# A change to a kernel

A Trainium2 kernel in raw Bass. Each change is traced through the code before it is run; then its result is given, and at the end why.

## The inputs

From the reference program:

~~~python
D_MODEL = 1024
BATCH = 1
SEQ = 512
DEPTH = 1
HEAD_DIM = 64
DIFF_HEADS = 4
DIFF_VDIM = 2 * HEAD_DIM
DIFF_WIDTH = DIFF_HEADS * DIFF_VDIM
DIL_HEADS = 4
DIL_WIDTH = DIL_HEADS * HEAD_DIM
DIL_WINDOWS = (128, 512, 2048)
DIL_DILATIONS = (1, 4, 16)
DIL_NKEYS = DIL_WINDOWS[0] // DIL_DILATIONS[0] + 1
MEM_HEADS = 4
MEM_WIDTH = MEM_HEADS * HEAD_DIM
N_MEM = 256
D_MIX = DIFF_WIDTH + DIL_WIDTH + MEM_WIDTH
C_DIFF_Q = 0
C_DIFF_K = C_DIFF_Q + DIFF_WIDTH
C_DIFF_V = C_DIFF_K + DIFF_WIDTH
C_DIL_Q = C_DIFF_V + DIFF_WIDTH
C_DIL_K = C_DIL_Q + DIL_WIDTH
C_DIL_V = C_DIL_K + DIL_WIDTH
C_MEM_Q = C_DIL_V + DIL_WIDTH
D_IN = C_MEM_Q + MEM_WIDTH
Q_BLOCK = 128
DIL_Q_BLOCK = 64
N_EXPERTS = 32
TOP_K = 4
D_FF = D_MODEL
SWIGLU_ALPHA = 1.702
SWIGLU_LIMIT = 7.0
MOE_BLOCK = 256
NORM_EPS = 1e-5
kernel_name = "hymba_diff_dilated_mem_moe_block"
_drawn_inputs = setup_inputs
def setup_inputs(seed: int = 0) -> dict:
    key = jax.random.key(seed)
    ks = jax.random.split(key, 18)
    f32 = jnp.float32
    def nrm(k, shape, scale):
        return jax.random.normal(k, shape, f32) * scale
    return {
        "x": nrm(ks[0], (BATCH, SEQ, D_MODEL), 1.0),
        "mem": nrm(ks[1], (BATCH, N_MEM, D_MODEL), 1.0),
        "attn_norm_g": 1.0 + nrm(ks[2], (DEPTH, D_MODEL), 0.02),
        "mem_norm_g": 1.0 + nrm(ks[3], (DEPTH, D_MODEL), 0.02),
        "w_in": nrm(ks[4], (DEPTH, D_MODEL, D_IN), D_MODEL ** -0.5),
        "diff_lambda_qk": nrm(ks[5], (DEPTH, 4, HEAD_DIM), 0.1),
        "diff_subln_g": 1.0 + nrm(ks[6], (DEPTH, DIFF_VDIM), 0.02),
        "w_mem_kv": nrm(ks[7], (DEPTH, D_MODEL, 2 * MEM_WIDTH), D_MODEL ** -0.5),
        "w_out": nrm(ks[8], (DEPTH, D_MIX, D_MODEL), D_MIX ** -0.5),
        "ffn_norm_g": 1.0 + nrm(ks[9], (DEPTH, D_MODEL), 0.02),
        "w_router": nrm(ks[10], (DEPTH, D_MODEL, N_EXPERTS), D_MODEL ** -0.5),
        "b_router": nrm(ks[11], (DEPTH, N_EXPERTS), 0.01),
        "w_gate_up": nrm(ks[12], (DEPTH, N_EXPERTS, D_MODEL, 2 * D_FF), D_MODEL ** -0.5),
        "b_gate_up": nrm(ks[13], (DEPTH, N_EXPERTS, 2 * D_FF), 0.01),
        "w_down": nrm(ks[14], (DEPTH, N_EXPERTS, D_FF, D_MODEL), D_FF ** -0.5),
        "b_down": nrm(ks[15], (DEPTH, N_EXPERTS, D_MODEL), 0.01),
        "final_norm_g": 1.0 + nrm(ks[16], (D_MODEL,), 0.02),
    }
def setup_inputs(seed=0):
    import zlib
    import numpy as np
    out = dict(_drawn_inputs(seed))
    spreads = {}
    factors = {'mem_norm_g': 6.366,
     'b_gate_up': 23.871,
     'b_down': 27.567,
     'final_norm_g': 8.171,
     'diff_lambda_qk': 3.029,
     'diff_subln_g': 6.07,
     'ffn_norm_g': 3.053,
     'b_router': 4.22}
    for name, (base, spread) in spreads.items():
        noise = np.random.default_rng([zlib.crc32(name.encode()), seed]).standard_normal(out[name].shape)
        drawn = base * np.exp(spread * noise) if base else spread * noise
        out[name] = __import__('jax').numpy.asarray(drawn.astype(out[name].dtype))
    for name, factor in factors.items():
        out[name] = (out[name] * factor).astype(out[name].dtype)
    return out
~~~

## The kernel

This version passes the check below. Parts that the changes do not touch are left out, as marked.

~~~python
import math
from contextlib import ExitStack
import numpy as np
import concourse.bass as bass
from concourse import mybir
F32 = mybir.dt.float32
F32R = mybir.dt.float32r
I32 = mybir.dt.int32
U32 = mybir.dt.uint32
ALU = mybir.AluOpType
ACT = mybir.ActivationFunctionType
AX_X = mybir.AxisListType.X
P = 128
D = 1024
KT = D // P
S = 512
NT = S // P
MEM = 256
DH = 64
HEADS = 4
DIL = ((128, 1), (512, 4), (2048, 16))
E = 32
TOPK = 4
# ... lines 24 to 34 left out
MAX_BLOCKS = 48
MAX_LOOPS = 46
NO_ROW = 2 * TOPK * S
C_IDENT, C_TRI, C_ONES, C_IOTA = 0, P, 2 * P, 3 * P
# ... lines 39 to 45 stand in the diff
    slopes = [2.0 ** (-8.0 * (i + 1) / 8) for i in range(8)]
    out = np.full((8, P, S), NEG, np.float32)
# ... lines 48 to 53 left out
def constants():
# ... lines 55 to 59 left out
    c[:, C_IOTA:C_IOTA + P] = p[None, :]
    for t in range(NT):
# ... lines 62 to 67 stand in the diff
    short = [[(kind, p, qb) for kind in ("dil", "mem") for p in range(2)] for qb in range(NT)]
    tasks = diff[:14] + [("mix", 0, 0), ("mix", 0, 1)] + diff[14:] + [("mix", 0, 2)]
# ... lines 70 to 73 left out
def hymba_layer(nc, x, mem, attn_norm_g, mem_norm_g, w_in, diff_lambda_qk, diff_subln_g, w_mem_kv,
                w_out, ffn_norm_g, w_router, b_router, w_gate_up, b_gate_up, w_down, b_down,
                final_norm_g, const, postab, out):
    x_rows = x.rearrange("b (t p) d -> p (b t) d", p=P)
# ... lines 78 to 83 stand in the diff
    y_tiles = y_dram.rearrange("(t p r) d -> t p r d", p=P, r=TOPK)
    def weight_columns(w, c):
        return w.rearrange("(k p) n -> p k n", p=P)[:, :, c * UC:(c + 1) * UC]
# ... lines 87 to 93 stand in the diff
            return ctx.enter_context(nc.sbuf_tensor(name, shape, dt))
        def sem(name):
            return ctx.enter_context(nc.semaphore(name))
# ... lines 97 to 99 left out
        R = sb("turned", [P, 2 * KT * S], F32R)
        F = sb("arena", [P, 15360], F32)
        cst = sb("cst", [P, N_CONST], F32)
# ... lines 103 to 107 left out
        psum = [gu_psum[:, i * 512:(i + 1) * 512] for i in range(4)]
        turn_psum = ctx.enter_context(nc.psum_tensor("turn_bank", [P, 2 * 512], F32))
        psum += [turn_psum[:, i * 512:(i + 1) * 512] for i in range(2)]
        end_psum = ctx.enter_context(nc.psum_tensor("bank", [P, 2 * 512], F32))
        psum += [end_psum[:, i * 512:(i + 1) * 512] for i in range(2)]
        pair_sc = gu_psum[:, :].rearrange("p (r j s) -> p r j s", r=2, j=2)
        last_banks = [turn_psum[:, :], gu_psum[:, 1024:2048], end_psum[:, :], gu_psum[:, 0:1024]]
        z_psum = [None] + [psum[4 + t][:, 0:E] for t in range(1, NT)]
# ... lines 116 to 121 stand in the diff
        ones = cst[:, C_ONES:C_ONES + P]
        iota = cst[:, C_IOTA:C_IOTA + P]
        g_attn, g_mem, g_ffn = (gains[:, i * KT:(i + 1) * KT] for i in range(3))
        g_mix = gains[:, 3 * KT:3 * KT + 1]
        act_hi = R[:, 0:KT * S].rearrange("p (k s) -> p k s", k=KT)
# ... lines 127 to 142 left out
        dil_v = F[:, 7168:8192].rearrange("p (t n) -> p t n", t=NT)
        mem_v = F[:, 8192:8704].rearrange("p (t n) -> p t n", t=2)
        mem_k = F[:, 8704:9216].rearrange("p (t n) -> p t n", t=2)
        pos = F[:, 9216:13312].rearrange("p (h u) -> p h u", h=8)
        probs = F[:, 13312:15360].rearrange("p (i j s) -> p i j s", i=2, j=2)
# ... lines 148 to 153 stand in the diff
        at = [9216]
        def small(n):
            at[0] += n
            assert at[0] <= 11264
            return F[:, at[0] - n:at[0]]
# ... lines 159 to 186 left out
        first_hot = F[:, 8192:8704].rearrange("p (t s) -> p t s", t=NT)
        lane_hot = [F[:, c0 + i * P:c0 + (i + 1) * P] for c0 in (8192, 13568) for i in range(8)]
        lane_four = [F[:, c0 + i * 4 * P:c0 + (i + 1) * 4 * P].rearrange("p (i s) -> p i s", i=4)
                     for c0 in (8192, 13568) for i in range(2)]
        blk_hot = F[:, 11264:13568].rearrange("p (i j b) -> p i j b", i=NT * TOPK, j=3)
# ... lines 192 to 210 stand in the diff
        g_final = F[:, 11264:12288]
        back = raw[:, 0:NT, :]
        third = [raw[:, 4 + t // 2, t % 2 * D:(t % 2 + 1) * D] for t in range(NT)]
        fourth = [F[:, d0:d0 + D] for d0 in (4096, 5120, 7168, 8192)]
        scaled = back[:, 2, D:2 * D]
        hx, lx = (R[:, i * D:(i + 1) * D].rearrange("p (k s) -> p k s", k=KT) for i in (0, 1))
        ha, la = (R[:, i * D:(i + 1) * D].rearrange("p (k s) -> p k s", k=KT) for i in (2, 3))
# ... lines 218 to 221 left out
        gains_turned, gains_ready = sem("gains_turned"), sem("gains_ready")
        const_in, gains_in, mem_in, x_in, pos_in, lam_in_s = (
            sem(n) for n in ("const_in", "gains_in", "mem_in", "x_in", "pos_in", "lam_in_s"))
        raw_in = [sem(f"raw_in{i}") for i in range(6)]
        hi_ready, lo_ready, half_used = sem("hi_ready"), sem("lo_ready"), sem("half_used")
        dve_seq = sem("dve_seq")
        squares, x_squares, last_square = sem("squares"), sem("x_squares"), sem("last_square")
        normed = sem("normed")
        turn_in, turn_hi, turn_lo = sem("turn_in"), sem("turn_hi"), sem("turn_lo")
        proj_in, proj_out = sem("proj_in"), sem("proj_out")
        lam_dots, lam_exp, lam_ready = sem("lam_dots"), sem("lam_exp"), sem("lam_ready")
        sc_ready, max_done, exp_done, prob_ready = (
            sem(n) for n in ("sc_ready", "max_done", "exp_done", "prob_ready"))
        pt_in, pt_out, mix_lo, pv_done, out_done, rows_normed = (
            sem(n) for n in ("pt_in", "pt_out", "mix_lo", "pv_done", "out_done", "rows_normed"))
        x_again, wo_in, wo_done = [sem(f"x_again{i}") for i in range(2)], sem("wo_in"), sem("wo_done")
        rows_out = sem("rows_out")
        router_in, g_row_in = sem("router_in"), sem("g_row_in")
        ht_in, ht_act, ht_dve, lg_in, z_out = (sem(n) for n in ("ht_in", "ht_act", "ht_dve", "lg_in", "z_out"))
        w_rt_ready, top_ready, gates_e = sem("w_rt_ready"), sem("top_ready"), sem("gates_e")
        first_ready, first_in, exp_in, exp_ready, past_ready = (
            sem(n) for n in ("first_ready", "first_in", "exp_in", "exp_ready", "past_ready"))
        gather_go, scatter_go = sem("gather_go"), sem("scatter_go")
        chosen_ready, rank_in, hot_ready, tab_in, tab_ready = (
            sem(n) for n in ("chosen_ready", "rank_in", "hot_ready", "tab_in", "tab_ready"))
# ... lines 247 to 252 stand in the diff
        map_ready, map_in, map_out, part_in, part_added = (
            sem(n) for n in ("map_ready", "map_in", "map_out", "part_in", "part_added"))
        gu_done, up_ready, prod_ready, sig_ready, act_ready = (
            sem(n) for n in ("gu_done", "up_ready", "prod_ready", "sig_ready", "act_ready"))
        y_free = sem("y_free")
        gu_half, up_half, prod_half, sig_half = (sem(n) for n in ("gu_half", "up_half", "prod_half", "sig_half"))
        gf_in, fin_sum, fin_out, tail_go = sem("gf_in"), sem("fin_sum"), sem("fin_out"), sem("tail_go")
        row_zero, last_hot_ready, norm_ready, scaled_ready, fin_act = (
            sem(n) for n in ("row_zero", "last_hot_ready", "norm_ready", "scaled_ready", "fin_act"))
        pair_back = [sem(f"pair_back{t}") for t in range(NT)]
        third_back = [sem(f"third_back{t}") for t in range(NT)]
        last_back = [sem(f"last_back{t}") for t in range(NT)]
        out_sent = sem("out_sent")
# ... lines 266 to 341 left out
        GU, DN = KT, KT // 2
# ... lines 343 to 346 left out
        def _(sp):
# ... lines 348 to 353 left out
            sp.dma_start(cst[:, :], const).then_inc(const_in, 16)
# ... lines 355 to 360 left out
                    sp.dma_start(pos, postab.rearrange("h p u -> p h u")).then_inc(pos_in, 16)
            sp.wait_ge(sc_ready, N_DIFF)
            sp.dma_start(F[:, 2 * D:4 * D].rearrange("p (t d) -> p t d", t=2), x_rows[:, 0:2, :]).then_inc(x_again[0], 16)
            sp.wait_ge(pt_in, turned[("mix", 0, NT - 1)] + 1)
            sp.dma_start(F[:, 0:2 * D].rearrange("p (t d) -> p t d", t=2), x_rows[:, 2:4, :]).then_inc(x_again[1], 16)
            def gate_up(e, k, i, free=None):
                if free is not None:
                    sp.wait_ge(lo_ready, free)
                sp.dma_start(raw[:, i % 6, :].rearrange("p (e n) -> p e n", e=1),
                             gu_dram[bass.ds(e, 1), :, k, :]
                             .rearrange("e p n -> p e n")).then_inc(raw_in[i % 6], 16)
            def down(e, j, i, free):
                sp.wait_ge(lo_ready, free)
                sp.dma_start(raw[:, i % 6, :].rearrange("p (k n) -> p k n", k=2),
                             dn_dram[bass.ds(e, 1), :, 2 * j:2 * j + 2, :]
                             .rearrange("e p k n -> p (e k) n")).then_inc(raw_in[i % 6], 16)
            for k in range(4):
                gate_up(0, k, k, 13 + k)
# ... lines 379 to 381 left out
            for t in (0, 2, 3):
                sp.wait_ge(normed, 6 + t + 1 + t // 3)
                sp.dma_start(h_dram[t * P:(t + 1) * P, :], xn[:, t, :]).then_inc(rows_out, 16)
# ... lines 385 to 387 left out
            gate_up(0, 4, 4)
            sp.wait_ge(exp_ready, 1)
            loops = sp.value_load(loops_i[0:1, :], min_val=E - 1, max_val=MAX_LOOPS)
            with sp.Fori(1, loops + 1) as b:
                before, e = (sp.value_load(exp_i[0:1, bass.ds(b + i, 1)], min_val=0, max_val=E - 1)
                             for i in (-1, 0))
                for k in range(GU):
                    gate_up(e, k, GU + k, b * 12 + (7 + k))
                for j in range(DN):
                    down(before, j, 2 * GU + j, b * 12 + (7 + GU + j))
            e = sp.value_load(exp_i[0:1, bass.ds(loops, 1)], min_val=0, max_val=E - 1)
            for j in range(DN):
                down(e, j, GU + j, loops * 12 + (19 + j))
            early, later = sp.snap(loops * 16 + 16), sp.snap(loops * 16 + 32)
            split = [sp.snap(loops * 12 + (23 + n)) for n in range(6)]
            sp.wait_ge(y_sent, early)
            sp.sem_inc(tail_go, 1)
            for t in range(NT):
                sp.wait_ge(lo_ready, split[t])
                sp.dma_start(back[:, t, :].rearrange("p (r d) -> p r d", r=2), y_tiles[t][:, 0:2, :]).then_inc(pair_back[t], 16)
            sp.wait_ge(lo_ready, split[5])
            sp.sem_inc(tail_go, 1)
# ... lines 410 to 423 left out
        def _(pool):
# ... lines 425 to 427 left out
            pool.dma_start(lam_in, diff_lambda_qk.to_broadcast([P, 4, DH])).then_inc(lam_in_s, 16)
            pool.wait_ge(max_done, N_DIFF)
            pool.dma_start(w_rt, w_router[0].rearrange("(k p) e -> p k e", p=P)).then_inc(router_in, 16)
            pool.dma_start(b_rt, b_router.to_broadcast([P, E])).then_inc(router_in, 16)
            pool.wait_ge(max_done, real[("dil", 1, NT - 1)] + 1)
            pool.dma_start(g_row, ffn_norm_g.to_broadcast([P, D])).then_inc(g_row_in, 16)
            pool.wait_ge(normed, 6 + 2)
            pool.dma_start(h_dram[P:2 * P, :], xn[:, 1, :]).then_inc(y_sent, 16)
            pool.wait_ge(rows_out, 16 * (NT - 1))
            pool.wait_ge(y_sent, 16)
            pool.wait_ge(xtp_done, 1)
            for g in range(2):
                for i in range(2):
# ... lines 441 to 458 stand in the diff
            pool.wait_ge(bias_ready, 2)
            pool.dma_start(bias_dram, bias).then_inc(bias_saved, 16)
            pool.tensor_copy(idx_scatter, y_row_i[:, bass.ds(loops, 1)]).then_inc(idx_ready, 1)
            pool.wait_ge(idx_ready, 2)
            pool.wait_ge(row_zero, 2)
            pool.indirect_dma_start(y_dram, bass.IndirectOffsetOnAxis(idx_scatter, 0), y_row, None,
                                    bounds_check=TOPK * S - 1, oob_is_err=False).then_inc(y_sent, 16)
            def scatter(b, n_idx):
                copied, rows, sent = pool.snap(n_idx), pool.snap(b + 2), pool.snap(b * 16 + 32)
                pool.wait_ge(y_sent, sent)
                pool.tensor_copy(idx_scatter, y_row_i[:, bass.ds(b, 1)]).then_inc(idx_ready, 1)
                pool.wait_ge(idx_ready, copied)
                pool.wait_ge(y_free, rows)
                pool.sem_inc(scatter_go, 1)
                pool.indirect_dma_start(y_dram, bass.IndirectOffsetOnAxis(idx_scatter, 0), y_row, None,
                                        bounds_check=TOPK * S - 1, oob_is_err=False).then_inc(y_sent, 16)
            def bias_of_block(b):
                e = pool.value_load(exp_i[0:1, bass.ds(b, 1)], min_val=0, max_val=E - 1)
# ... lines 477 to 493 stand in the diff
                a.wait_ge(raw_sem, value)
                if not isinstance(half, int):
# ... lines 496 to 500 left out
                a.activation(home, raw_ap, ACT.Copy).then_inc(hi_ready, 1)
            def hi_a(half):
                hi(half, split_home(half)[0], raw[:, half % 4, :], raw_in[half % 4], 16 * (half // 4 + 1))
            def turned_half(t, q, src):
# ... lines 505 to 507 left out
                a.activation(hT[:, t % 2, 4 * q:4 * q + 4, :], src.rearrange("p (k s) -> p k s", k=4),
                             ACT.Copy).then_inc(ht_act, 1)
# ... lines 510 to 514 left out
            def hi_m(i, b=None):
                half, value = 16 + i, raw_value(i)
                hi(half if b is None else (b - 1) * 12 + half, w_hi[:, half % 4, :], raw[:, i % 6, :],
                   raw_in[i % 6], value if b is None else (b - 1) * 32 + value)
# ... lines 519 to 538 left out
            def proj_evac(n, dst, width):
                wait_tile(a, n)
                a.activation(dst, psum[proj_bank(n)][:, 0:width], ACT.Copy).then_inc(proj_out, 1)
# ... lines 542 to 565 left out
            for i in range(STEPS):
# ... lines 567 to 577 left out
                if t is not None:
# ... lines 579 to 587 left out
                    else:
# ... lines 589 to 592 left out
                        a.activation(pt[:, r % 2, 0:heads, 0:n], pair_turn[:, 0:heads, 0:n], ACT.Copy).then_inc(pt_out, 1)
# ... lines 594 to 626 left out
            hi_m(3)
            def turn_x(q, n, into=hx, turned_rows=xtp_done):
# ... lines 629 to 634 stand in the diff
                             psum[6 + q][:, :].rearrange("p (k s) -> p k s", k=4), ACT.Copy).then_inc(ahi_ready, 1)
            def sigmoid(n):
# ... lines 637 to 639 left out
            def y_out(used, column, sent, bank=4):
                a.wait_ge(half_used, used)
                a.wait_ge(y_sent, sent)
                for c in range(2):
                    ins = a.activation(y_row[:, c * 512:(c + 1) * 512], psum[bank + c][:, :], ACT.Copy,
# ... lines 645 to 651 stand in the diff
                hi_m(i)
            for i in range(GU, GU + 2):
# ... lines 654 to 665 stand in the diff
                a.activation(y_row[:, c * 512:(c + 1) * 512], cst[:, 0:512], ACT.Copy, scale=0.0).then_inc(row_zero, 1)
            a.wait_ge(exp_ready, 1)
            loops = a.value_load(loops_i[0:1, :], min_val=E - 1, max_val=MAX_LOOPS)
# ... lines 669 to 689 stand in the diff
            hi_m(GU + 12, b)
            hi_m(GU + 13, b)
            turn_act(0, b + 1, hx)
            turn_act(1, b + 1, hx)
            y_out(b * 12 + (16 + GU), bass.ds(b - 1, 1), b * 16 + 16)
# ... lines 695 to 697 left out
            a.activation(gates_turned, psum[7][:, 0:P], ACT.Copy).then_inc(map_out, 1)
# ... lines 699 to 705 left out
            a.activation(x1[2], scaled, ACT.Copy, scale=nrm[:, 1, 2:3]).then_inc(fin_act, 1)
        @block.vector
        def _(v):
# ... lines 709 to 727 left out
            def lo(half, home, raw_ap):
                v.wait_ge(hi_ready, half + 1)
                v.tensor_tensor(home[1], raw_ap, home[0].bitcast(F32), ALU.subtract).then_inc(lo_ready, 1)
            def lo_a(half):
                lo(half, split_home(half), raw[:, half % 4, :])
            def lo_m(i, b=None):
                half = 16 + i
                lo(half if b is None else (b - 1) * 12 + half, (w_hi[:, half % 4, :], w_lo[:, half % 4, :]),
                   raw[:, i % 6, :])
# ... lines 737 to 743 left out
            for t in range(2):
                v.tensor_scalar(mr[:, t, :], mr[:, t, :], nrm[:, 1, t:t + 1], None, ALU.mult).then_inc(normed, 1)
            v.wait_ge(gains_turned, 1)
            link(v.tensor_copy(gains[:, :], psum[7][:, MEM:MEM + 3 * KT + 1]))
            v.tensor_scalar(g_mix, g_mix, 1.0 - LAM_INIT, None, ALU.mult).then_inc(gains_ready, 1)
            v.wait_ge(gains_ready, 1)
            lo_a(0)
            for k in range(KT):
                v.wait_ge(turn_hi, k + 1)
                v.scalar_tensor_tensor(out=mem_lo[:, k, :], in0=psum[k][:, 0:MEM], scalar=g_mem[:, k:k + 1],
                                       in1=mem_hi[:, k, :].bitcast(F32), op0=ALU.mult,
                                       op1=ALU.subtract).then_inc(turn_lo, 1)
# ... lines 756 to 760 left out
            for t in range(NT):
                v.tensor_scalar(xr[:, t, :], xr[:, t, :], nrm[:, 1, t:t + 1], None, ALU.mult).then_inc(normed, 1)
            lo_a(1)
            for k in range(KT):
# ... lines 765 to 767 left out
                v.scalar_tensor_tensor(out=act_lo[:, k, :], in0=psum[4 + k % 4][:, :], scalar=g_attn[:, k:k + 1],
                                       in1=act_hi[:, k, :].bitcast(F32), op0=ALU.mult,
                                       op1=ALU.subtract).then_inc(turn_lo, 1)
# ... lines 771 to 781 left out
            def soft(t):
# ... lines 783 to 786 left out
                if t[0] == "mem":
                    link(v.tensor_reduce(st[:, 0:2], pair_sc[:, r % 2, :, 0:n], AX_X, ALU.max))
                    v.tensor_scalar(st[:, 2:4], st[:, 0:2], -SCALE, None, ALU.mult).then_inc(max_done, 1)
# ... lines 790 to 797 left out
                v.tensor_scalar(st[:, 2:4], st[:, 0:2], -1.0, None, ALU.mult).then_inc(max_done, 1)
            def combine(t):
# ... lines 800 to 810 left out
                v.scalar_tensor_tensor(out=p1, in0=p2, scalar=st[:, 7:8], in1=p1, op0=ALU.mult,
                                       op1=ALU.add).then_inc(prob_ready, 1)
            mixes = [0]
            def finish(t):
                if t[0] == "mix":
# ... lines 816 to 820 left out
                    v.scalar_tensor_tensor(out=mix_low[t[1]][part], in0=src, scalar=g_mix if t[1] == 0 else 1.0,
                                           in1=mix_hi[t[1]][part].bitcast(F32), op0=ALU.mult,
                                           op1=ALU.subtract).then_inc(mix_lo, 1)
# ... lines 824 to 828 left out
                if kind != "diff":
                    rows = qk[:, (8 if kind == "dil" else 12) + h, qb * P:(qb + 1) * P]
                    v.tensor_tensor(rows.rearrange("p (j d) -> p j d", j=2), o[:, 0:P].rearrange("p (j d) -> p j d", j=2),
                                    stat[:, r % 8, 6:8].unsqueeze(2).to_broadcast([P, 2, DH]),
                                    ALU.mult).then_inc(out_done, 1)
# ... lines 834 to 839 left out
            def norm_heads(t):
# ... lines 841 to 843 left out
                rows = qk[:, 0:HEADS, qb * P:(qb + 1) * P]
                v.tensor_tensor(rows, rows, nrm[:, 1, qb * HEADS:(qb + 1) * HEADS].unsqueeze(2)
                                .to_broadcast([P, HEADS, P]), ALU.mult).then_inc(rows_normed, 1)
# ... lines 847 to 863 left out
            def norm_rows(t, cols=slice(0, D)):
                v.scalar_tensor_tensor(out=xn[:, t, cols], in0=x1[t][:, cols], scalar=nrm[:, 1, t:t + 1], in1=g_row[:, cols],
                                       op0=ALU.mult, op1=ALU.mult).then_inc(normed, 1)
            def add_residual(j):
# ... lines 868 to 872 left out
                v.tensor_tensor(half_row, psum[BANK["out", j]], half_row, ALU.add).then_inc(wo_done, 1)
            for i in range(ALL_STEPS):
# ... lines 875 to 905 left out
                if i == 34:
                    v.wait_ge(router_in, 32)
                    v.tensor_tensor(w_rt, w_rt, g_ffn.unsqueeze(2).to_broadcast([P, KT, E]), ALU.mult).then_inc(w_rt_ready, 1)
# ... lines 909 to 913 left out
            v.tensor_tensor(chosen_sum[:, 1, :], chosen_sum[:, 0, :], chosen[:, 2, :], ALU.add).then_inc(chosen_ready, 1)
# ... lines 915 to 920 left out
            v.tensor_scalar(ntop, top[:, :, 0], -1.0, None, ALU.mult).then_inc(top_ready, 1)
# ... lines 922 to 945 left out
            v.tensor_scalar(past_end, iota[0:E, 0:MAX_BLOCKS], end_turned, None, ALU.is_ge).then_inc(past_ready, 1)
# ... lines 947 to 967 left out
            def lane_compare(i):
                v.tensor_tensor(lane_four[i], iota.unsqueeze(1).to_broadcast([P, 4, P]),
                                loc_f[:, 4 * i:4 * i + 4].unsqueeze(2).to_broadcast([P, 4, P]),
                                ALU.is_equal).then_inc(hot_ready, 1)
            def read_table():
                v.wait_ge(tab_in, 1)
                link(v.tensor_scalar(y_row_i, tab_psum[:, 0:MAX_BLOCKS], float(NO_ROW), None, ALU.add))
# ... lines 975 to 980 stand in the diff
                link(v.tensor_copy(exp_i, exp_f))
                link(v.tensor_scalar(n_blk[:, 0:1], b_end[:, E - 1:E], 1.0, None, ALU.subtract))
                v.tensor_copy(loops_i, n_blk[:, 0:1]).then_inc(exp_ready, 1)
                v.wait_ge(exp_ready, 1)
            def split_biases():
# ... lines 986 to 991 left out
                for r0 in (E, 3 * E):
                    v.tensor_tensor(bias[r0:r0 + E, :], bias_in[r0:r0 + E, :], bias[r0:r0 + E, :].bitcast(F32),
                                    ALU.subtract).then_inc(bias_ready, 1)
            def turn_x(q, n, high=hx, low=lx):
# ... lines 996 to 1001 stand in the diff
                                high[:, 4 * q:4 * q + 4, :].bitcast(F32), ALU.subtract).then_inc(alo_ready, 1)
            def choose(into, ready, column):
                v.tensor_scalar(into, cst[:, C_ROWMOD:C_ROWMOD + 1].to_broadcast([P, P]), exp_f[:, column], None,
                                ALU.is_equal).then_inc(ready, 1)
            def clamp(n):
                v.wait_ge(gu_done, n)
# ... lines 1008 to 1010 left out
                v.scalar_tensor_tensor(out=up_t, in0=pairs[:, 0, :], scalar=LIMIT, in1=up_t, op0=ALU.min,
                                       op1=ALU.mult).then_inc(prod_ready, 1)
            def activate(n, turns):
                v.wait_ge(sig_ready, n)
                if turns is not None:
                    v.wait_ge(atp_done, turns)
                v.scalar_tensor_tensor(out=act, in0=sig_t, scalar=SIG_LIMIT, in1=up_t, op0=ALU.min,
                                       op1=ALU.mult).then_inc(act_ready, 1)
# ... lines 1019 to 1022 left out
            v.wait_ge(xtp_done, 1)
            lane_compare(0)
            turn_x(1, 2, ha, la)
            lo_m(2)
            lo_m(3)
            choose(pick, pick_ready, slice(0, 1))
# ... lines 1029 to 1034 stand in the diff
            turn_x(1, 4)
            for q, (ready, up_s, prod_s) in enumerate(((gu_half, up_half, prod_half), (gu_done, up_ready, prod_ready))):
                v.wait_ge(ready, 1)
                pairs = gu_psum[:, q * D:(q + 1) * D].rearrange("p (i two) -> p two i", two=2)
                part = up_t[:, q * 512:(q + 1) * 512]
                v.tensor_scalar(part, pairs[:, 1, :], 1.0 + LIMIT, 1.0 - LIMIT, ALU.min, ALU.max).then_inc(up_s, 1)
                v.wait_ge(up_s, 1)
# ... lines 1042 to 1071 stand in the diff
            lo_m(GU + 11, b)
# ... lines 1073 to 1080 stand in the diff
            lo_m(GU + 15, b)
            link(v.tensor_copy(last_tok, tok_i[:, bass.ds(b, 1)]))
            for t in range(NT):
                v.tensor_scalar(last_hot[:, t, :], iota, float(t * P), last_tok, ALU.add,
# ... lines 1085 to 1087 left out
            for t, r in order:
# ... lines 1089 to 1098 left out
                rows = (back[:, t, 0:D], back[:, t, D:2 * D], third[t], fourth[t], last_banks[t])[r]
                v.tensor_tensor(x1[t], x1[t], rows, ALU.add).then_inc(fin_sum, 1)
            v.wait_ge(gf_in, 80)
            v.wait_ge(fin_sum, 3 * NT + 1 + 3)
            v.tensor_tensor(scaled, x1[2], g_final, ALU.mult).then_inc(scaled_ready, 1)
            v.wait_ge(squares, 7 + NT)
            rsqrt(NT, 0, norm_ready)
            for t in (0, 1, 3):
                v.scalar_tensor_tensor(out=x1[t], in0=x1[t], scalar=nrm[:, 1, t:t + 1], in1=g_final,
                                       op0=ALU.mult, op1=ALU.mult).then_inc(fin_out, 1)
        @block.tensor
        def _(pe):
# ... lines 1111 to 1135 left out
            def project_out(j):
# ... lines 1137 to 1141 left out
                for kk in range(4):
                    rows = (slice(None), kk, slice(t * P, (t + 1) * P))
# ... lines 1144 to 1175 left out
            pe.transpose(psum[7][:, MEM:MEM + 3 * KT + 1], gain_rows, ident[0:3 * KT + 1, 0:3 * KT + 1]).then_inc(gains_turned, 1)
# ... lines 1177 to 1212 left out
            for i in range(ALL_STEPS):
                t = task(i)
                if is_real(t):
# ... lines 1216 to 1226 left out
                    for j in range(2):
                        rows = slice(j * DH, (j + 1) * DH)
# ... lines 1229 to 1307 left out
            pe.wait_ge(first_ready, 1)
            for q in range(2):
# ... lines 1310 to 1316 stand in the diff
                    pe.wait_ge(past_ready, 1)
                    pe.matmul(exp_psum, ones[0:E, :], past_end, start=True, stop=True).then_inc(exp_in, 1)
            def fill_table():
                for n in range(NT * TOPK):
                    i = (n + 4) % (NT * TOPK)
                    if n % 4 == 0:
                        pe.wait_ge(hot_ready, n // 4 + 1)
# ... lines 1324 to 1329 stand in the diff
                return half % 4
            def gate_up(k, i, b, rows=(hx, lx), between=None):
                slot = half_in(i, b)
                for c in range(4):
                    if c == 2 and between is not None:
                        between()
                    ins = three(psum[c], (rows[0][:, k, :], rows[1][:, k, :]), w_part(slot, c * 512, (c + 1) * 512),
                                first=k == 0)
                ins.then_inc(half_used, 1)
            def first_bias(q, ready):
                pe.wait_ge(pick_ready, 1)
                pe.wait_ge(bias_ready, 2)
                for c in range(2):
                    rows = slice(c * 2 * E, (c + 1) * 2 * E)
# ... lines 1344 to 1346 left out
            def gu_bias(b):
                pe.wait_ge(bias_now_in, b * 64)
                for c in range(4):
# ... lines 1350 to 1360 stand in the diff
                for k in range(KT):
                    ins = pe.transpose(psum[6 + k // 4][:, k % 4 * P:(k % 4 + 1) * P],
                                       act[:, k * P:(k + 1) * P], ident)
                ins.then_inc(atp_done, 1)
# ... lines 1365 to 1373 left out
            pe.wait_ge(xlo_ready, 1)
            for k in range(GU):
                if k == 4:
                    pe.wait_ge(xlo_ready, 2)
# ... lines 1378 to 1398 stand in the diff
            pe.wait_ge(sig_half, 1)
            one_block(1, lambda: pe.wait_ge(sig_ready, 1))
            with pe.Fori(2, loops) as b:
                pe.wait_ge(sig_ready, b)
# ... lines 1403 to 1415 stand in the diff
                    turn_acts(b + 1)
                down(j, 2 * GU + j, b)
# ... lines 1418 to 1424 stand in the diff
                down(j, GU + j, b + 1, (hx, lx), 0)
            pe.wait_ge(gf_in, 80)
            pe.wait_ge(map_out, 1)
            pe.wait_ge(last_hot_ready, NT)
            def part(t, c):
                rows = slice(t * E, (t + 1) * E)
# ... lines 1431 to 1474 left out
~~~

## The check

Each version is built for the chip and then run in the instruction-level simulator with its race detector on. The run must end, and the outputs must be finite and agree with the reference within bounds. A version can fail by a data race, a semaphore race, a deadlock, NaN or inf, wrong values, a read of memory that it has not written, or a refusal by the build. The simulator fills memory that was never written with NaN and refuses most reads of bytes that still belong to an earlier tile.

## Change 1, to the kernel above

~~~diff
--- before.py
+++ after.py
@@ -39,7 +39,9 @@
 C_TOK = 4 * P
 C_ROWMOD = C_TOK + NT
 C_FIRST = C_ROWMOD + 1
-N_CONST = C_FIRST + 2 * NT
+C_QUARTER = C_FIRST + 2 * NT
+N_CONST = C_QUARTER + 1
+Q = P // 4
 def position_tables():
     p = np.arange(P)[:, None]
     dist = p - (np.arange(S)[None, :] - (S - P))
@@ -62,6 +64,7 @@
         c[:, C_TOK + t] = TOPK * (t * P + p) - NO_ROW
         c[:, C_FIRST + 2 * t] = t * P + p - NO_ROW
     c[:, C_ROWMOD] = p % E
+    c[:, C_QUARTER] = p // Q
     return c
 def attention_tasks():
     diff = [("diff", h, qb) for qb in range(NT) for h in range(HEADS)]
@@ -78,6 +81,7 @@
     mem_rows = mem.rearrange("b (t p) d -> p (b t) d", p=P)
     out_rows = out.rearrange("b (t p) d -> p (b t) d", p=P)
     h_dram = nc.dram_tensor("normed_rows", (S, D), F32).ap()
+    h_quarters = h_dram.rearrange("s (a n) -> (s a) n", a=4)
     y_dram = nc.dram_tensor("expert_rows", (TOPK * S, D), F32).ap()
     bias_dram = nc.dram_tensor("split_biases", (P, FF), F32).ap()
     bias_rows = bias_dram.rearrange("(g i e) (h n) -> i e h g n", g=2, i=2, h=2)
@@ -87,7 +91,7 @@
     phase_a = [weight_columns(w_mem_kv[0], 0)] + [weight_columns(w_in[0], c) for c in range(5)] \
         + [weight_columns(w_out[0], c) for c in range(2)]
     out_halves = [(6 + c, k0) for k0 in (0, KT // 2) for c in range(2)]
-    gu_dram = w_gate_up[0].rearrange("e (k p) n -> e p k n", p=P)
+    gu_dram = w_gate_up[0].rearrange("e (p k) n -> e p k n", p=P)
     dn_dram = w_down[0].rearrange("e (k p) n -> e p k n", p=P)
     with ExitStack() as ctx:
         def sb(name, shape, dt):
@@ -116,6 +120,8 @@
         rank_psum, count_psum = psum[4][:, 0:NT * E], psum[5][:, 0:E]
         first_psum, tab_psum = psum[6][:, 0:2], psum[5][:, 0:2 * MAX_BLOCKS]
         exp_psum = psum[5][:, 2 * MAX_BLOCKS:3 * MAX_BLOCKS]
+        spread_psum = psum[5][:, 3 * MAX_BLOCKS:7 * MAX_BLOCKS]
+        turned_eight = end_psum[:, :].rearrange("p (k s) -> p k s", k=KT)
         pair_turn = turn_psum[:, :].rearrange("p (j s) -> p j s", j=2)
         ident = cst[:, C_IDENT:C_IDENT + P]
         tri = cst[:, C_TRI:C_TRI + P]
@@ -148,6 +154,7 @@
         diff_v = raw[:, 4, :].rearrange("p (t n) -> p t n", t=NT)
         pt = raw[:, 5, :].rearrange("p (i j s) -> p i j s", i=2, j=2)
         xn = F[:, 4096:8192].rearrange("p (t d) -> p t d", t=NT)
+        xn_parts = F[:, 4096:8192].rearrange("p (t s k) -> p t k s", t=NT, k=KT)
         hT = raw[:, 4, :].rearrange("p (i k s) -> p i k s", i=2, k=KT)
         g_row = F[:, 12288:13312]
         square_junk = F[:, 7168:8192]
@@ -192,19 +199,24 @@
         end_turned, past_end = F[0:E, 15008:15009], F[0:E, 15016:15016 + MAX_BLOCKS]
         end_junk = F[0:E, 15072:15072 + E]
         tabs = F[:, 14592:14592 + 8 * MAX_BLOCKS].rearrange("p (i b) -> p i b", i=8)
-        gate_t, exp_f = (tabs[:, i, :] for i in (1, 2))
+        tok_f, gate_t, exp_f = (tabs[:, i, :] for i in range(3))
         y_row_i = tabs[:, 4, :].bitcast(I32)
         tok_i = tabs[:, 5, :].bitcast(I32)
         exp_i = tabs[:, 6, :].bitcast(I32)
         loops_i = tabs[:, 7, 0:1].bitcast(I32)
         idx_gather = F[:, 15000:15001].bitcast(I32)
         idx_scatter = F[:, 15001:15002].bitcast(I32)
+        idx_four = F[:, 15002:15006].bitcast(I32)
+        quarter_idx = F[:, 15104:15104 + 4 * MAX_BLOCKS].bitcast(I32)
         bias_in = F[:, 6144:6144 + FF]
         b_dn = F[:, 12288:12288 + D]
         gates_turned = F[:, 13312:13312 + P]
         last_hot = F[:, 13568:13568 + S].rearrange("p (t s) -> p t s", t=NT)
         last_tok = nrm[:, 0, 8:9]
+        spread = F[:, 7168:7168 + 4 * P]
         h_row = F[:, 4096:5120]
+        h_parts = h_row.rearrange("p (s k) -> p k s", k=KT)
+        h_turn = h_row.rearrange("p (c s k) -> p c k s", c=4, k=KT)
         act = F[:, 5120:6144]
         y_row = F[:, 6144:7168]
         up_t, sig_t = F[:, 7168:8192], F[:, 8192:9216]
@@ -247,6 +259,8 @@
         bias_in_s, bias_ready = sem("bias_in_s"), sem("bias_ready")
         idx_ready, h_in, y_sent = (sem(n) for n in ("idx_ready", "h_in", "y_sent"))
         xtp_done, xhi_ready, xlo_ready = sem("xtp_done"), sem("xhi_ready"), sem("xlo_ready")
+        spread_ready, rows_turned, tok_ready, spread_in, quarters_ready = (
+            sem(n) for n in ("spread_ready", "rows_turned", "tok_ready", "spread_in", "quarters_ready"))
         atp_done, ahi_ready, alo_ready = sem("atp_done"), sem("ahi_ready"), sem("alo_ready")
         pick_ready = sem("pick_ready")
         ones_ready, bias_saved, bias_now_in = sem("ones_ready"), sem("bias_saved"), sem("bias_now_in")
@@ -441,18 +455,26 @@
                     r0 = (2 * g + i) * E
                     pool.dma_start(bias_in[r0:r0 + E, :].rearrange("e (c n) -> e c n", c=2),
                                    b_gate_up[0].rearrange("e (c g n) -> g e c n", c=2, g=2)[g]).then_inc(bias_in_s, 16)
+            for c in range(4):
+                pool.tensor_copy(spread[:, c * P:(c + 1) * P].rearrange("p (a s) -> p a s", a=4),
+                                 ident[:, c * Q:(c + 1) * Q].unsqueeze(1).to_broadcast([P, 4, Q])).then_inc(spread_ready, 1)
             pool.wait_ge(exp_ready, 1)
             loops = pool.value_load(loops_i[0:1, :], min_val=E - 1, max_val=MAX_LOOPS)
-            def gather(column, n):
+            def gather_quarters(column, n):
                 n = n if isinstance(n, int) else pool.snap(n)
-                pool.tensor_copy(idx_gather, tok_i[:, column]).then_inc(idx_ready, 1)
+                pool.tensor_copy(idx_four, quarter_idx.rearrange("p (c b) -> p c b", c=4)[:, :, column]
+                                 .rearrange("p c b -> p (c b)")).then_inc(idx_ready, 1)
                 pool.wait_ge(idx_ready, n)
                 pool.sem_inc(gather_go, 1)
-                pool.indirect_dma_start(h_row, None, h_dram,
-                                        bass.IndirectOffsetOnAxis(idx_gather, 0),
-                                        bounds_check=S - 1, oob_is_err=False).then_inc(h_in, 16)
+                for c in range(4):
+                    pool.indirect_dma_start(h_row[:, c * 256:(c + 1) * 256], None, h_quarters,
+                                            bass.IndirectOffsetOnAxis(idx_four[:, c:c + 1], 0),
+                                            bounds_check=4 * S - 1, oob_is_err=False).then_inc(h_in, 16)
             pool.wait_ge(tab_ready, 1)
-            gather(slice(1, 2), 1)
+            pool.tensor_copy(idx_gather, tok_i[:, 1:2]).then_inc(idx_ready, 1)
+            pool.wait_ge(idx_ready, 1)
+            pool.indirect_dma_start(h_row, None, h_dram, bass.IndirectOffsetOnAxis(idx_gather, 0),
+                                    bounds_check=S - 1, oob_is_err=False).then_inc(h_in, 16)
             pool.dma_start(g_final, final_norm_g.unsqueeze(0).to_broadcast([P, D])).then_inc(gf_in, 16)
             for t in range(NT):
                 pool.dma_start(b_dn[t * E:(t + 1) * E, :], b_down[0]).then_inc(gf_in, 16)
@@ -477,17 +499,22 @@
                 for c in range(4):
                     pool.dma_start(bias_now[c * E:c * E + 2, :].unsqueeze(1),
                                    bias_rows[:, bass.ds(e, 1), c // 2, c % 2, :]).then_inc(bias_now_in, 16)
+            pool.wait_ge(xtp_done, 2)
+            pool.wait_ge(quarters_ready, 1)
+            gather_quarters(slice(2, 3), 3)
             pool.wait_ge(bias_saved, 16)
-            with pool.Fori(1, loops) as b:
-                pool.wait_ge(xtp_done, b + 1)
-                gather(bass.ds(b + 1, 1), b * 2 + 1)
-                bias_of_block(b)
-                scatter(b - 1, b * 2 + 2)
-            pool.wait_ge(xtp_done, loops + 1)
+            bias_of_block(1)
+            with pool.Fori(1, loops - 1) as b:
+                pool.wait_ge(rows_turned, b)
+                gather_quarters(bass.ds(b + 2, 1), b * 2 + 2)
+                pool.wait_ge(gu_done, b + 1)
+                bias_of_block(b + 1)
+                scatter(b - 1, b * 2 + 3)
+            pool.wait_ge(gu_done, loops)
             bias_of_block(loops)
+            scatter(loops - 2, loops * 2)
             scatter(loops - 1, loops * 2 + 1)
             pool.wait_ge(y_sent, loops * 16 + 32)
-            pool.wait_ge(h_in, loops * 16)
         @block.scalar
         def _(a):
             def hi(half, home, raw_ap, raw_sem, value):
@@ -629,6 +656,12 @@
                 a.wait_ge(turned_rows, n)
                 a.activation(into[:, 4 * q:4 * q + 4, :],
                              psum[6 + q][:, :].rearrange("p (k s) -> p k s", k=4), ACT.Copy).then_inc(xhi_ready, 1)
+            def split_rows(n):
+                a.wait_ge(rows_turned, n)
+                a.activation(hx, turned_eight, ACT.Copy).then_inc(xhi_ready, 1)
+            def split_act(n):
+                a.wait_ge(atp_done, n)
+                a.activation(ha, turned_eight, ACT.Copy).then_inc(ahi_ready, 1)
             def turn_act(q, n, into=ha):
                 a.wait_ge(atp_done, n)
                 a.activation(into[:, 4 * q:4 * q + 4, :],
@@ -645,7 +678,6 @@
                                        scale=gate_t[:, column])
                 ins.then_inc(y_free, 1)
             a.sem_inc(y_free, 1)
-            a.sem_inc(ahi_ready, 1)
             turn_x(0, 1, ha, first_in)
             turn_x(1, 1, ha)
             for i in range(4, GU):
@@ -654,12 +686,12 @@
                 hi_m(i)
             turn_x(0, 2)
             turn_x(1, 2)
+            hi_m(GU + 2)
             for q, (ready, done_s) in enumerate(((prod_half, sig_half), (prod_ready, sig_ready))):
                 a.wait_ge(ready, 1)
                 a.activation(sig_t[:, q * 512:(q + 1) * 512],
                              gu_psum[:, q * D:(q + 1) * D].rearrange("p (i two) -> p two i", two=2)[:, 0, :], ACT.Sigmoid,
                              scale=ALPHA).then_inc(done_s, 1)
-            hi_m(GU + 2)
             hi_m(GU + 3)
             a.wait_ge(bias_ready, 2)
             for c in range(2):
@@ -669,21 +701,18 @@
             with a.Fori(1, loops) as b:
                 for i in range(4, 7):
                     hi_m(GU + i, b)
-                turn_act(0, b)
-                turn_act(1, b)
+                split_act(b)
                 for i in range(7, 12):
                     hi_m(GU + i, b)
                 sigmoid(b + 1)
-                turn_x(0, b + 2)
-                turn_x(1, b + 2)
+                split_rows(b)
                 for i in range(12, 16):
                     hi_m(GU + i, b)
                 y_out(b * 12 + (16 + GU), bass.ds(b - 1, 1), b * 16 + 16)
             b = loops
             for i in range(4, 7):
                 hi_m(GU + i, b)
-            turn_act(0, b)
-            turn_act(1, b)
+            split_act(b)
             for i in range(7, 12):
                 hi_m(GU + i, b)
             sigmoid(b + 1)
@@ -975,6 +1004,11 @@
                 link(v.tensor_copy(gate_t, tab_psum[:, MAX_BLOCKS:2 * MAX_BLOCKS]))
                 v.tensor_scalar(tok_i, y_row_i, 2, None, ALU.arith_shift_right).then_inc(tab_ready, 1)
                 v.wait_ge(tab_ready, 1)
+                v.tensor_copy(tok_f, tok_i).then_inc(tok_ready, 1)
+            def number_quarters():
+                v.wait_ge(spread_in, 1)
+                v.tensor_scalar(quarter_idx, spread_psum, 4.0, cst[:, C_QUARTER:C_QUARTER + 1], ALU.mult,
+                                ALU.add).then_inc(quarters_ready, 1)
             def number_blocks():
                 v.wait_ge(exp_in, 1)
                 link(v.tensor_scalar(exp_f, exp_psum, float(E - 1), None, ALU.min))
@@ -996,6 +1030,18 @@
                 v.wait_ge(xhi_ready, n)
                 v.tensor_tensor(low[:, 4 * q:4 * q + 4, :], psum[6 + q][:, :].rearrange("p (k s) -> p k s", k=4),
                                 high[:, 4 * q:4 * q + 4, :].bitcast(F32), ALU.subtract).then_inc(xlo_ready, 1)
+            def turn_rows(n_h):
+                v.wait_ge(h_in, n_h)
+                for c in range(4):
+                    ins = v.transpose(turned_eight[:, :, c * Q:(c + 1) * Q],
+                                      h_turn[:, c])
+                ins.then_inc(rows_turned, 1)
+            def split_rows(n):
+                v.wait_ge(xhi_ready, n)
+                v.tensor_tensor(lx, turned_eight, hx.bitcast(F32), ALU.subtract).then_inc(xlo_ready, 1)
+            def split_act(n):
+                v.wait_ge(ahi_ready, n)
+                v.tensor_tensor(la, turned_eight, ha.bitcast(F32), ALU.subtract).then_inc(alo_ready, 1)
             def turn_act(q, n, high=ha, low=la):
                 v.wait_ge(ahi_ready, n)
                 v.tensor_tensor(low[:, 4 * q:4 * q + 4, :], psum[6 + q][:, :].rearrange("p (k s) -> p k s", k=4),
@@ -1029,6 +1075,7 @@
             read_table()
             for i in range(4, GU):
                 lo_m(i)
+            number_quarters()
             split_biases()
             lo_m(GU)
             turn_x(0, 3)
@@ -1042,30 +1089,29 @@
                 v.scalar_tensor_tensor(out=part, in0=pairs[:, 0, :], scalar=LIMIT, in1=part, op0=ALU.min,
                                        op1=ALU.mult).then_inc(prod_s, 1)
             lo_m(GU + 1)
+            lo_m(GU + 2)
             v.wait_ge(sig_half, 1)
             activate(1, None)
-            lo_m(GU + 2)
             lo_m(GU + 3)
             loops = v.value_load(loops_i[0:1, :], min_val=E - 1, max_val=MAX_LOOPS)
             with v.Fori(1, loops) as b:
                 for i in range(4, 7):
                     lo_m(GU + i, b)
-                turn_act(0, b * 2)
-                turn_act(1, b * 2 + 1)
-                for i in range(7, 11):
+                split_act(b)
+                for i in range(7, 10):
                     lo_m(GU + i, b)
+                turn_rows(b * 64 + 16)
+                lo_m(GU + 10, b)
                 clamp(b + 1)
                 lo_m(GU + 11, b)
-                turn_x(0, b * 2 + 3)
-                turn_x(1, b * 2 + 4)
+                split_rows(b + 4)
                 activate(b + 1, b)
                 for i in range(12, 16):
                     lo_m(GU + i, b)
             b = loops
             for i in range(4, 7):
                 lo_m(GU + i, b)
-            turn_act(0, b * 2)
-            turn_act(1, b * 2 + 1)
+            split_act(b)
             for i in range(7, 11):
                 lo_m(GU + i, b)
             clamp(b + 1)
@@ -1073,8 +1119,8 @@
             activate(b + 1, b)
             lo_m(GU + 12, b)
             lo_m(GU + 13, b)
-            turn_act(0, b * 2 + 2, hx, lx)
-            turn_act(1, b * 2 + 3, hx, lx)
+            turn_act(0, b + 1, hx, lx)
+            turn_act(1, b + 2, hx, lx)
             link(v.tensor_tensor(picked, picked, gate_e.unsqueeze(3).to_broadcast([P, NT, TOPK, E]), ALU.mult))
             v.tensor_reduce(gate_map, picked.rearrange("p t k e -> p t e k"), AX_X, ALU.add).then_inc(map_ready, 1)
             lo_m(GU + 14, b)
@@ -1310,7 +1356,7 @@
                 pe.wait_ge(normed, 6 + NT + q)
                 for k in range(4):
                     for t in range(NT):
-                        ins = pe.matmul(psum[6 + q][:, k * P:(k + 1) * P], xn[:, t, (4 * q + k) * P:(4 * q + k + 1) * P],
+                        ins = pe.matmul(psum[6 + q][:, k * P:(k + 1) * P], xn_parts[:, t, 4 * q + k],
                                         first_hot[:, t, :], start=t == 0, stop=t == NT - 1)
                 ins.then_inc(xtp_done if q else first_in, 1)
                 if q == 0:
@@ -1324,6 +1370,13 @@
                     ins = pe.matmul(tab_psum, lane_hot[i], blk_hot[:, i, 0:2, :].rearrange("p j b -> p (j b)"),
                                     start=n == 0, stop=n == NT * TOPK - 1)
                 ins.then_inc(tab_in, 1)
+            def spread_tokens():
+                pe.wait_ge(spread_ready, 4)
+                pe.wait_ge(tok_ready, 1)
+                for c in range(4):
+                    ins = pe.matmul(spread_psum[:, c * MAX_BLOCKS:(c + 1) * MAX_BLOCKS], spread[:, c * P:(c + 1) * P], tok_f,
+                                    start=True, stop=True)
+                ins.then_inc(spread_in, 1)
             def half_in(i, b):
                 half = 16 + i
                 pe.wait_ge(lo_ready, half + 1 if b is None else (b - 1) * 12 + (half + 1))
@@ -1350,11 +1403,10 @@
                     rows = slice(c * E, c * E + 2)
                     ins = pe.matmul(psum[c], ones_r[rows, :], bias_now[rows, :], start=False, stop=True)
                 ins.then_inc(gu_done, 1)
-            def turn_rows(n_h):
-                pe.wait_ge(h_in, n_h)
+            def turn_first_rows():
+                pe.wait_ge(h_in, 16)
                 for k in range(KT):
-                    ins = pe.transpose(psum[6 + k // 4][:, k % 4 * P:(k % 4 + 1) * P],
-                                       h_row[:, k * P:(k + 1) * P], ident)
+                    ins = pe.transpose(psum[6 + k // 4][:, k % 4 * P:(k % 4 + 1) * P], h_parts[:, k], ident)
                 ins.then_inc(xtp_done, 1)
             def turn_acts(n):
                 pe.wait_ge(act_ready, n)
@@ -1378,21 +1430,22 @@
                 gate_up(k, k, None, (ha, la), (lambda: first_bias(0, gu_half)) if k == GU - 1 else None)
                 if k == 1:
                     fill_table()
+                if k == 4:
+                    spread_tokens()
                 if k == GU - 2:
-                    turn_rows(16)
+                    turn_first_rows()
             first_bias(1, gu_done)
             pe.wait_ge(ones_ready, 1)
             pe.wait_ge(exp_ready, 1)
             loops = pe.value_load(loops_i[0:1, :], min_val=E - 1, max_val=MAX_LOOPS)
             def one_block(b, between=None):
-                pe.wait_ge(xlo_ready, b * 2 + 2)
+                pe.wait_ge(xlo_ready, b + 3)
                 for k in range(GU):
                     gate_up(k, GU + k, b, between=between if k == 0 else None)
                     if k == 2:
                         turn_acts(b)
                 gu_bias(b)
-                pe.wait_ge(alo_ready, b * 2)
-                turn_rows(b * 16 + 16)
+                pe.wait_ge(alo_ready, b)
                 pe.wait_ge(y_free, b)
                 for j in range(DN):
                     down(j, 2 * GU + j, b)
@@ -1403,13 +1456,13 @@
                 one_block(b)
             b = loops
             pe.wait_ge(sig_ready, b)
-            pe.wait_ge(xlo_ready, b * 2 + 2)
+            pe.wait_ge(xlo_ready, b + 3)
             for k in range(GU):
                 gate_up(k, GU + k, b)
                 if k == 2:
                     turn_acts(b)
             gu_bias(b)
-            pe.wait_ge(alo_ready, b * 2)
+            pe.wait_ge(alo_ready, b)
             pe.wait_ge(y_free, b)
             for j in range(DN):
                 if j == DN - 1:
@@ -1418,7 +1471,7 @@
             pe.wait_ge(sig_ready, b + 1)
             for j in range(DN):
                 if j % 2 == 0:
-                    pe.wait_ge(alo_ready, b * 2 + (1 + j // 2))
+                    pe.wait_ge(alo_ready, b + (1 + j // 2))
                 if j == DN - 1:
                     pe.wait_ge(map_ready, 1)
                     pe.transpose(psum[7][:, 0:P], gate_map.rearrange("p t e -> p (t e)"), ident).then_inc(map_in, 1)
~~~

### Trace

1. The diff in order.
- Constants: `C_QUARTER` column, `Q = 32`, `N_CONST` one larger.
- `h_quarters` views `h_dram` as (2048, 256). `gu_dram` becomes `(p k)`, so row p*8+k goes with k.
- PSUM names: `spread_psum` is bank 5, columns 144:336; `turned_eight` is both `end_psum` banks (6, 7).
- SBUF views: `xn_parts`, `h_parts`, `h_turn`, `tok_f` (tabs 0), `idx_four` 15002:15006, `quarter_idx` 15104:15296, `spread` 7168:7680.
- Five semaphores.
- Pool: four `spread` copies, four quarter gathers per block, new loop order.
- Scalar and vector: `split_rows`, `split_act`, DVE `turn_rows`, `number_quarters`.
- PE: `spread_tokens`, `turn_first_rows`, new wait counts.

2. Contraction order. Gate/up weights put row p*8+k at partition p of slice k. `xn_parts` "(t s k) -> t k s" gives element s*8+k, so output partition s holds feature s*8+k. `h_parts` agrees. DVE path: `h_turn` "(c s k) -> c k s" has s = 32, k = 8, so the column of `h_row` is c*256+s*8+k. A 32×32 transpose puts row group a, column s at partition a*32+s, slot (k, token in group). Full partition a*32+s must hold feature (a*32+s)*8+k = a*256+s*8+k. So partition group a must hold quarter a, and column chunk c must hold tokens 32c to 32c+31.

3. Does the gather deliver that? Gather c puts at partition a*32+s row `idx_four[:, c]`, which must be 4*tok(c*32+s)+a. `spread` chunk c, shape [128, 4, 32], is `ident[:, c*32 + s]` repeated over a. As lhsT, out[m=a*32+s, b] = tok_f[c*32+s, b]. Then times 4.0 plus p // 32. The layout agrees. fp32 matmul of integers by one-hot: token below 512, exact unless a padded lane is negative or large. `y_row_i` is table plus NO_ROW = 4096; the shift by 2 makes a no-row lane 1024, and 4*1024 exceeds 2047, so it is skipped through `bounds_check=4 * S - 1`. Exact.

4. Skipped lanes: previous `h_row` bytes stay. `h_row` overlays xn tile 0, written and finite; the first gather had the same property. Later stale values are finite. But the transpose mixes quarters: token j's four quarters are all skipped together, so a stale lane is private to its own column. Harmless.

5. `h_row` hazard: F 4096:5120 is written by gather for block index 2 (column 2) after `xtp_done` 2, i.e. after `turn_first_rows`. `xtp_done` increments: the initial q=1 matmuls (1), then `turn_first_rows` (2). Good. Loop b gathers after `rows_turned >= b`, which comes from DVE transposes. `rows_turned` is attached to the fourth of four; the DVE is in order and the first three finish earlier.

6. `h_in` counts: first gather 16, then 64 each. DVE trip 1: 1*64+16 = 80, matching 16+64. The column-2 gather is issued before the Pool loop, trip 1 then column 3. DVE loop 1..loops-1 needs gathers columns 2..loops. Pool loop 1..loops-2 gathers columns 3..loops. Total matches. Next gather waits `rows_turned`, which follows the full `h_in`, so mixing of gathers does not happen.

7. `idx_ready` counts: gather copy 1, `idx_scatter` copy 2 (`wait_ge(idx_ready, 2)`), quarters 3. Trip b: quarters copy waits 2b+2 (b=1: 4), scatter waits 2b+3 (5). After loops-2 trips, count is 3+2(loops-2) = 2*loops-1; the trailing scatters wait 2*loops and 2*loops+1. Exact. `idx_four` rewritten while descriptors read it? `rows_turned` follows `h_in`. Closed.

8. `bias_of_block`. Originally bias b was loaded after `xtp_done >= b+1`, which on PE followed gu_bias(b-1). Now block 1 loads right after the `bias_saved` wait; that is the first use of `bias_now`, as PE's first block uses `pick` and `bias`. In trip b, `gu_done >= b+1` precedes `bias_of_block(b+1)`: `gu_done` reaches 1 from first_bias, b+1 from gu_bias(b), so bias b has been read. The final wait `gu_done >= loops` comes from gu_bias(loops-1). `bias_now_in` waits b*64: four DMAs each. Good.

9. Does Pool deadlock? Trip b waits `gu_done` b+1 before scatter(b-1). Scatter b-1 needs `y_free` b+1, set by `y_out` for trip b, after PE `down` of block b, which runs after gu_bias(b). Scalar `y_out` trip b waits `y_sent >= b*16+16`. At b=1 this is 32: h_dram 16 plus the row_zero scatter 16. Trip b=2 needs 48, from scatter(0), in Pool trip 1. Scatter 0 waits `y_sent` 32, `y_free` 2. Fine. The trailing scatter(loops-2) needs y_free loops, from trip loops-1. The pool waits `gu_done` loops first, also before it. Fine.

10. PSUM banks 6, 7. Trip b on PE: `turn_acts(b)` writes banks 6, 7 after k=2; it must follow DVE `split_rows` (read of rows). `one_block` waits `xlo_ready` b+3 first. `xlo_ready`: turn_x ha twice gives 1, 2; turn_x(0,3), (1,4) give 3, 4; the loop's split_rows gives 5 at b=1. Block 1 waits 4, block 2 waits 5. Good. `xhi_ready`: 4 before the loop; `split_rows(b + 4)` waits 5. Scalar's `split_rows` waits `rows_turned` b.

11. DVE `turn_rows(b)` writes banks 6, 7 after DVE `split_act(b)`, which itself waits `ahi_ready` b, so scalar's read is complete; DVE order covers its own read, by assumption, though same-engine overlap needs care: `lo_m` 7, 8, 9 stand between, each waiting for `hi_ready`. `ahi_ready`: the removed `sem_inc` makes it 0, split_act gives b. Tail: `turn_act(0, b+1, hx, lx)` waits loops+1, `alo_ready` loops+1 and loops+2 in the PE. Tail `turn_act(1, b+2)`. Matches.
 But `hx` is rewritten by scalar `split_rows(b)`: PE must be finished reading `hx` for block b. `gate_up` ends before `gu_done` b+1. Scalar's `sigmoid(b+1)` lies ahead, and waits on `prod_ready`, from DVE `clamp(b+1)` after `gu_done`. Closed. Scalar `split_act` overwrites `ha` for block b: the earlier reader is down of b-1, which ended before `y_out(b-1)` via `half_used`; closed. For b=1 the earlier reader is the first gate_up, followed by `gu_done` and sigmoid.

12. Does DVE writing banks 6, 7 collide with PE there? PE in that window writes psum[c] 0..3 and down banks 4, 5 (`y_out` bank=4). Different banks. `fill_table` used bank 5, whose columns 0:96 plus `exp_psum` 96:144 were read by then; `spread_psum` opens with start=True in bank 5, while DVE may read `tab_psum` or `exp_psum` in that bank.

13. `spread_tokens` waits `tok_ready`, produced after `tab_ready` reads, so `tab_psum` reads are done. `exp_psum` is read in `number_blocks`. Is that ordered before `spread_tokens`? The call order of `read_table()` and `number_blocks()` is partly in left-out DVE lines: `choose(pick, ...)` reads `exp_f` before `read_table`, so `number_blocks` ran earlier. Closed. Conversely `number_quarters` reads bank 5 while PE moves on: next bank-5 writer is `down`, which waits `alo_ready` 1, later in DVE order.

14. Does `tok_f` at tabs 0, with `v.tensor_copy(tok_f, tok_i)` after waiting `tab_ready`, hold NaN in any partition? All 128 partitions are written. `quarter_idx` 15104:15296 overlaps `end_junk` 15072:15104? No; it ends at 15104. tabs end at 14976; `idx_four` 15002:15006, `end_turned` 15008. F ends 15360. `lane_hot` second group is 13568:14592. Fine.

15. `spread` at 7168:7680 in the Pool: xn tile 3 is 4096+3*1024 = 7168:8192. Pool's copies follow `xtp_done >= 1`, hence all PE reads of `xn`, and `rows_out` for stores. Next writer: `up_t` 7168 by DVE, first after `gu_half`, which PE posts after spread_tokens. Closed. `bias_in` 6144:8192 (FF = 2048) however covers 7168:7680, if FF is 2D. `b_gate_up` arranged "e (c g n) -> g e c n", g=2: bias_in rows have c=2, n = FF/2 of 2*D_FF = 2048, so c*n = 1024 and FF = 1024. `bias_dram` (P, FF) with "(h n)" h=2 and 512-wide chunks agrees. So `bias_in` is 6144:7168, disjoint.

16. Operand legality. `v.transpose` of fp32, SBUF in, PSUM out, on [128, 8, 32] with input step 8: 32-wide blocks on the inner dimension. The Trainium skill gives the VectorE transpose as 32×32 blocks, and permits 4-byte PSUM writes. Each is 256 elements; output slices step 128 across two banks (k 0..3 bank 6, 4..7 bank 7). `h_turn[:, c]` is [p, k, s], matching shape. `idx_four` copied from int32 rearranged "p c b -> p (c b)" with b=1 merges step 48: legal. `quarter_idx` int32 output of fp32 op converts; integer.

17. Weight reads: `gu_dram` slices `[e, :, k, :]` at stride 8 rows, each 2048 contiguous. w_router uses "(k p)" with `hT`, untouched. Down unchanged.

18. Reordered `hi_m(GU + 2)` before the sigmoids on scalar and `lo_m(GU + 2)` before `activate(1)`: raw_in arrives from SP; its slot GU+2 home is `w_hi[(16+10)%4]`, freed by PE half_used of 22, which is gate_up k=6, before `first_bias(1)`. PE's k=6 needs no activation. No cycle. DVE `lo_m(GU + 1)` stays before. DVE `number_quarters` wait: `lo_m(7)` precedes `number_quarters`, needs PE to have used half 19 (k=3); spread_in follows k=4, needing no `lo_m` past lo_m(4). No cycle.

19. DVE loop `turn_rows` before `lo_m(GU+10)`: needs the gather for trip b, issued in Pool trip b-1 ahead of its `gu_done` wait; it depends on `rows_turned` b-1 and on scatter(b-3) in Pool trip b-2 having been issued. That scatter needs `y_free` b-1, i.e. `y_out` of trip b-2. DVE at trip b is past it. No cycle.

20. Weighing: every count traced closes, and the riskiest access, DVE writing banks 6 and 7, is taken as closed by `split_act(b)` and the `xlo_ready` wait of `b + 3`. Remaining doubt is the builder's handling of the 3-D transpose and of lines left out. The forecast is a pass.

Verdict before the run: it passes the check (chance of passing: 71 in 100).

### Result

The version failed with a data race.

~~~text
RaceCondition: Single-core race (core 0)
READ(arena) without proper synchronization with prior op WRITE(arena) which is DVE instruction #490, but this READ is only synchronized with DVE instructions through #489.
Prior Instruction I-2210 : DVE TensorScalarPtr out=[dt.float32@arena_set+7680:[[15360, 128], [1, 512]]] in=[dt.float32@arena_set+1536:[[15360, 128], [1, 512]], dt.float32@nrm_set+19:[[64, 128], [1, 1]], dt.float32@arena_set+12800:[[15360, 128], [1, 512]]] op0=AluOpType.mult reverse0=False op1=AluOpType.mult reverse1=False apply_transpose=False is_tensor_scalar_addr=False is_scalar_tensor_tensor=True is_tensor_tensor_scan=False negate_second_output=False  update:S[normed]++1
Current Instruction I-4199 :  PE Matmult out=[dt.float32@bank_set:[[1024, 128], [1, 128]]] in=[dt.float32@arena_set+8576:[[15360, 128], [1, 128]], dt.float32@arena_set+7168:[[15360, 128], [8, 128]]] start_tensor_calc=False stop_tensor_calc=True tile_size=(128, 128) tile_position=(0, 0) 
Prior Instruction Traceback:
  File 
~~~

## Why change 1 failed

Another version passed the same check. Against the failing version (the hunks that bear on the fault; 2 others are left out):

~~~diff
--- before.py
+++ after.py
@@ -91,6 +91,7 @@
     phase_a = [weight_columns(w_mem_kv[0], 0)] + [weight_columns(w_in[0], c) for c in range(5)] \
         + [weight_columns(w_out[0], c) for c in range(2)]
     out_halves = [(6 + c, k0) for k0 in (0, KT // 2) for c in range(2)]
+    gu_first = w_gate_up[0].rearrange("e (k p) n -> e p k n", p=P)
     gu_dram = w_gate_up[0].rearrange("e (p k) n -> e p k n", p=P)
     dn_dram = w_down[0].rearrange("e (k p) n -> e p k n", p=P)
     with ExitStack() as ctx:
@@ -154,7 +155,6 @@
         diff_v = raw[:, 4, :].rearrange("p (t n) -> p t n", t=NT)
         pt = raw[:, 5, :].rearrange("p (i j s) -> p i j s", i=2, j=2)
         xn = F[:, 4096:8192].rearrange("p (t d) -> p t d", t=NT)
-        xn_parts = F[:, 4096:8192].rearrange("p (t s k) -> p t k s", t=NT, k=KT)
         hT = raw[:, 4, :].rearrange("p (i k s) -> p i k s", i=2, k=KT)
         g_row = F[:, 12288:13312]
         square_junk = F[:, 7168:8192]
@@ -377,11 +377,11 @@
             sp.dma_start(F[:, 2 * D:4 * D].rearrange("p (t d) -> p t d", t=2), x_rows[:, 0:2, :]).then_inc(x_again[0], 16)
             sp.wait_ge(pt_in, turned[("mix", 0, NT - 1)] + 1)
             sp.dma_start(F[:, 0:2 * D].rearrange("p (t d) -> p t d", t=2), x_rows[:, 2:4, :]).then_inc(x_again[1], 16)
-            def gate_up(e, k, i, free=None):
+            def gate_up(e, k, i, free=None, rows=gu_first):
                 if free is not None:
                     sp.wait_ge(lo_ready, free)
                 sp.dma_start(raw[:, i % 6, :].rearrange("p (e n) -> p e n", e=1),
-                             gu_dram[bass.ds(e, 1), :, k, :]
+                             rows[bass.ds(e, 1), :, k, :]
                              .rearrange("e p n -> p e n")).then_inc(raw_in[i % 6], 16)
             def down(e, j, i, free):
                 sp.wait_ge(lo_ready, free)
@@ -406,7 +406,7 @@
                 before, e = (sp.value_load(exp_i[0:1, bass.ds(b + i, 1)], min_val=0, max_val=E - 1)
                              for i in (-1, 0))
                 for k in range(GU):
-                    gate_up(e, k, GU + k, b * 12 + (7 + k))
+                    gate_up(e, k, GU + k, b * 12 + (7 + k), gu_dram)
                 for j in range(DN):
                     down(before, j, 2 * GU + j, b * 12 + (7 + GU + j))
             e = sp.value_load(exp_i[0:1, bass.ds(loops, 1)], min_val=0, max_val=E - 1)
@@ -1356,7 +1357,7 @@
                 pe.wait_ge(normed, 6 + NT + q)
                 for k in range(4):
                     for t in range(NT):
-                        ins = pe.matmul(psum[6 + q][:, k * P:(k + 1) * P], xn_parts[:, t, 4 * q + k],
+                        ins = pe.matmul(psum[6 + q][:, k * P:(k + 1) * P], xn[:, t, (4 * q + k) * P:(4 * q + k + 1) * P],
                                         first_hot[:, t, :], start=t == 0, stop=t == NT - 1)
                 ins.then_inc(xtp_done if q else first_in, 1)
                 if q == 0:
~~~

The message names a DVE write of `arena` 7680, 512 wide, ending in `normed`++, and a PE matmul reading from 7168 at step 8 for 128 elements, 7168 to 8184. The write is the second half of tile 3 of `xn` (7168:8192). The read is `xn_parts[:, t, 4 * q + k]` with t = 3, k = 0, q = 0, output at the start of `bank`.

`normed` stands at 6 after the mem and x rows (2 + 4). Tiles 0 to 2 bring 7, 8 and 9; the halves of tile 3 bring 10 and 11. The PE waits `6 + NT + q`, so 10 for q = 0. That sufficed for contiguous columns 0:512. With step 8 every slice runs from one of the first eight columns to one of the last eight, so the wait is one increment short, which fits "only synchronized with DVE instructions through #489".

The repair restores contiguous `xn` slices and loads the first block's weights through `gu_first` in the matching `(k p)` order, leaving `gu_dram` to the loop. This cures the fault: q = 0 no longer reads the late half. The rule is in the code (semaphore count against columns read) and the message. A chip is harmed too: the overview page of the Trainium skill has engines ordered only by semaphores, so the PE may read stale columns.

The trace in hindsight. Step 2 went wrong. It checked `xn_parts` for layout only: "element s*8+k, so output partition s holds feature s*8+k". It did not ask whether the old wait still covered the moved read, and the matmul's `pe.wait_ge(normed, 6 + NT + q)` was never counted. Step 15 mentioned tile 3 at 7168:8192 but asked only when the reads of `xn` end, not when its writes do. Step 20's "every count traced closes" left out `normed`, so its forecast of a pass was unfounded.

The printed code showed it. A wait that depends on q means q = 0 needs less than q = 1, and `norm_rows` takes a `cols` slice. SP stores tile t after `6 + t + 1 + t // 3`, so tile 3 is complete only at 11, while q = 0 starts at 10.

Step 11's "DVE order covers its own read" also rested on no cited rule, though the step named three `lo_m` calls in between: the VectorE page says the DRAIN is no data-visibility fence, shown for read-after-write. The last step named that access as closed. The runs shown do not settle whether it would be reported, since two hunks of the passing version are not printed.

To carry over. When a change turns a contiguous slice into a strided one, recompute the first and last element of each read and check them against the wait in front of it, above all where the producer finishes a tile in parts and the wait value varies with the loop index.
